# A change to a kernel

A Trainium2 kernel in raw Bass. Each change is traced through the code before it is run; then its result is given, and at the end why.

## The inputs

From the reference program:

~~~python
D_MODEL = 1024
BATCH = 1
SEQ = 512
DEPTH = 2
HEAD_DIM = 64
N_HEADS = D_MODEL // HEAD_DIM
N_MIXERS = 4
GROUP_HEADS = N_HEADS // N_MIXERS
GROUP_WIDTH = GROUP_HEADS * HEAD_DIM
D_FF = 4 * D_MODEL
NORM_EPS = 1e-6
Q_BLOCK = 128
NEG_INF = -1e30
FORCE = 1e30
TINY = 1e-30
N_BUCKETS = 32
MAX_DISTANCE = 128
N_BIAS_HEADS = 3 * GROUP_HEADS
MOBA_BLOCK = 256
MOBA_TOPK = 3
MOBA_Q_CHUNK = 64
NSA_KV_DIM = HEAD_DIM
CMP_LEN = 32
CMP_STRIDE = 16
CMP_HIDDEN = 256
SLC_LEN = 64
SLC_TOPN = 4
WINDOW = 512
DIFF_HALF = HEAD_DIM // 2
SPLIT_SIZES = ((GROUP_WIDTH,) * 3
               + (GROUP_WIDTH,) * 3
               + (GROUP_WIDTH,)
               + (NSA_KV_DIM,) * 6
               + (3 * GROUP_HEADS,)
               + (GROUP_WIDTH,) * 3)
D_IN = sum(SPLIT_SIZES)
D_FF_2 = 2816
D_POOL = 256
POOL_WINDOWS = (2, 4, 8, 16)
POOL_GROUP = D_POOL // len(POOL_WINDOWS)
D_CONV = 256
CONV_WIDTH = 3
NA_HEADS = 8
NA_HEAD_DIM = 64
D_NA = NA_HEADS * NA_HEAD_DIM
def setup_inputs(seed=0):
    out = dict(first_inputs(seed))
    for name, value in second_inputs(seed + 1).items():
        if name != "x":
            out[name + "_2"] = value
    return out
def setup_inputs(seed=0):
    import zlib
    import numpy as np
    out = dict(_drawn_inputs(seed))
    spreads = {}
    factors = {'cmp_pos_k': 23.094,
     'cmp_pos_v': 3.044,
     'diff_lambda': 15.2,
     'pool_scale_2': 3.249,
     'rpb_2': 64.0}
    for name, (base, spread) in spreads.items():
        noise = np.random.default_rng([zlib.crc32(name.encode()), seed]).standard_normal(out[name].shape)
        drawn = base * np.exp(spread * noise) if base else spread * noise
        out[name] = jnp.asarray(drawn.astype(out[name].dtype))
    for name, factor in factors.items():
        out[name] = (out[name] * factor).astype(out[name].dtype)
    return out
~~~

## The kernel

This version passes the check below. Parts that the changes do not touch are left out, as marked.

~~~python
import math
from collections import namedtuple
from contextlib import ExitStack
import numpy as np
import concourse.bass as bass
from concourse import mybir
ALU = mybir.AluOpType
ACT = mybir.ActivationFunctionType
AX = mybir.AxisListType
F32 = mybir.dt.float32
F32R = mybir.dt.float32r
P = 128
# ... lines 13 to 20 left out
PAIRS = HEADS // 2
# ... lines 22 to 106 left out
UNITS = [Unit("nsa", pair, pair, t, branch) for pair in range(PAIRS) for t in range(NT) for branch in range(2)]
UNITS += [Unit("stick", 2 + pair, pair, t, 0) for pair in range(PAIRS) for t in range(NT)]
UNITS += [Unit("diff", 4 + pair, pair, t, hh) for pair in range(PAIRS) for hh in range(2) for t in range(NT)]
UNITS += [Unit("moba", 6 + pair, pair, t, 0) for pair in range(PAIRS) for t in range(NT)]
N_UNITS = len(UNITS)
N_STEPS = N_UNITS + 3
STAGES_A = 8
FIRST = [min(u for u, x in enumerate(UNITS) if x.stage == stage) for stage in range(STAGES_A)]
LAST = [max(u for u, x in enumerate(UNITS) if x.stage == stage) for stage in range(STAGES_A)]
CHUNK = [4, 5, 0, 1, 6, 7, 2, 3]
STICKS = range(FIRST[2], LAST[3] + 1)
RING = 4
def ring_slot(u):
    if u < STICKS.start:
        return u % RING
    if u in STICKS:
        return 1 + (u - STICKS.start) % (RING - 1)
    return (0, 3, 1, 2)[(u - STICKS.stop) % RING]
SLOT_OF = [ring_slot(u) for u in range(N_UNITS)]
HELD_BY = [max([v for v in range(u) if SLOT_OF[v] == SLOT_OF[u]], default=None) for u in range(N_UNITS)]
LOGITS_HELD = max(u for u in range(STICKS.start) if SLOT_OF[u] == 0)
# ... lines 128 to 140 left out
MAPS1 = NORMS1 = TRS1 = 2 * N_UNITS
def columns(**widths):
    at, out = 0, {}
# ... lines 144 to 152 left out
def emit(nc, x_in, weights, const_in, bucket_in, par1_in, par2_in, table_in, rpb_in, out):
    with ExitStack() as ctx:
        def sb(name, shape, dtype=F32):
            return ctx.enter_context(nc.sbuf_tensor(name, shape, dtype))
        def sem(name):
            return ctx.enter_context(nc.semaphore(name))
# ... lines 159 to 203 left out
        ring = cut(2 * RING * SEQ).rearrange("p (b s) -> p b s", b=2 * RING)
        score, prob = ring[:, 0:2, :], ring[:, 2:2 * RING, :]
# ... lines 206 to 233 left out
        def logits_of(u):
            return logits[(u - FIRST[2]) % 2]
# ... lines 236 to 239 left out
        def tiles_of(unit):
            return (unit.t + 1) * P
# ... lines 242 to 268 left out
        h1v = sb("h1v", [P, 2, HEADS, CMP_PAD])
        vc_diag = sb("vc_diag", [P, GROUP])
        cmp_bias = sb("cmp_bias", [P, NT, HEADS, CMP_PAD])
        cmp_mask = sb("cmp_mask", [P, NT, HEADS, CMP_PAD])
        pc = sb("pc", [P, NT, HEADS, CMP_PAD])
        pcg = sb("pcg", [P, NT, HEADS, CMP_PAD])
        beats = score[:, 0, :].rearrange("p (b n) -> p b n", b=2)
        centre_row = sb("centre_row", [1, SEQ], F32R)
        ones_row = sb("ones_row", [1, P], F32R)
        tab33 = sb("tab33", [N_BUCKETS + 1, 12])
        def bank(name):
            return ctx.enter_context(nc.psum_tensor(name, [P, SEQ], F32))
        acc = [bank("acc0"), bank("acc1")]
        scp = [bank("score0"), bank("score1")]
        trp = [bank("trans0"), bank("trans1")]
        outp, spare = bank("outp"), bank("spare")
        w_loaded = [sem(f"w_loaded{s}") for s in range(SLOTS)]
        pieces_done = sem("pieces_done")
        evacuated = [sem("evacuated0"), sem("evacuated1")]
        const_rest = sem("const_rest")
        const_loaded, x_loaded, table_loaded = sem("const_loaded"), sem("x_loaded"), sem("table_loaded")
        par_loaded, rpb_loaded = sem("par_loaded"), sem("rpb_loaded")
        split_done, high_done = sem("split_done"), sem("high_done")
        op_raw, op_hi, op_lo = sem("op_raw"), sem("op_hi"), sem("op_lo")
        last_squared = sem("last_squared")
        centre_summed, centre_ready, centre_out, first_centred = (
            sem("centre_summed"), sem("centre_ready"), sem("centre_out"), sem("first_centred"))
        squares_added, ln_total, mean_squared, var_ready = (
            sem("squares_added"), sem("ln_total"), sem("mean_squared"), sem("var_ready"))
        hid_ready, relu_ready = sem("hid_ready"), sem("relu_ready")
        bias_stored = sem("bias_stored")
        rows_stored, t5_loaded, stored = sem("rows_stored"), sem("t5_loaded"), sem("stored")
        pe_end, act_end, dve_end, pool_end = sem("pe_end"), sem("act_end"), sem("dve_end"), sem("pool_end")
        x_turned, vec_ready, vec_copied, tab_set, zeroed = (sem("x_turned"), sem("vec_ready"), sem("vec_copied"),
                                                            sem("tab_set"), sem("zeroed"))
        scaled_hi, scaled_lo, out_done = sem("scaled_hi"), sem("scaled_lo"), sem("out_done")
        squared, summed, rstd_ready = sem("squared"), sem("summed"), sem("rstd_ready")
        chunk_squared, square_added = sem("chunk_squared"), sem("square_added")
        stat_ready, ln_stat_ready = sem("stat_ready"), sem("ln_stat_ready")
        ln_summed, ln_squared, ln_var, ln_rstd, ln_scaled = (
            sem("ln_summed"), sem("ln_squared"), sem("ln_var"), sem("ln_rstd"), sem("ln_scaled"))
        lam_dots, lam_exps = sem("lam_dots"), sem("lam_exps")
        v_ready = sem("v_ready")
        v_turned, v_copied = sem("v_turned"), sem("v_copied")
        bias_loaded = [None if a is None else sem(f"bias_loaded{n}") for n, a in enumerate(stage_bias)]
        bias_ready = sem("bias_ready")
# ... lines 315 to 321 stand in the diff
        ns_turned, ns_keys, blocks_ready, hid_sq, hid_poly, hid_exp, gelu_ready = (
            sem("ns_turned"), sem("ns_keys"), sem("blocks_ready"), sem("hid_sq"),
            sem("hid_poly"), sem("hid_exp"), sem("gelu_ready"))
        cmp_kv, cmp_copied, cmp_scores, cmp_shift, cmp_exp, pc_ready, pc_turned, pc_copied, imp_ready = (
            sem("cmp_kv"), sem("cmp_copied"), sem("cmp_scores"), sem("cmp_shift"), sem("cmp_exp"),
            sem("pc_ready"), sem("pc_turned"), sem("pc_copied"), sem("imp_ready"))
        gate_exp = sem("gate_exp")
        silu_ready = sem("silu_ready")
        pooled, pool_mm = sem("pooled"), sem("pool_mm")
        pair_read = sem("pair_read")
        out_turned, out_copied = sem("out_turned"), sem("out_copied")
        def big_pad(n, wide):
            return big[:, n * wide:(n + 1) * wide]
        block = ctx.enter_context(nc.Block())
        def settle(eng, *waits):
            waits = [(s, eng.compute_val(value)) for s, value in waits]
            eng.wait_ge(const_loaded, 16)
            for s, value in waits:
                eng.wait_ge(s, value)
        def begin(eng, stage):
            settle(eng, *[(end, stage) for end in (pe_end, act_end, dve_end, pool_end)])
        def finish(eng, end):
            eng.drain().then_inc(end, 1)
        @block.sync
        def _(sp):
            first = CONST["neg_rows"][1]
            sp.dma_start(const[:, 0:first], const_in[:, 0:first]).then_inc(const_loaded, 16)
            sp.dma_start(space[:, 0:2 * NT, :].rearrange("p (t h) s -> p t (h s)", t=NT),
                         x_in.rearrange("(t p) d -> p t d", p=P)).then_inc(x_loaded, 16)
            def piece(offset, width, slot, split):
                if split is not None:
                    sp.wait_ge(split_done, split)
                sp.dma_start(wraw[:, slot, 0:width], bass.AP(weights.tensor, offset, [[width, P], [1, width]])
                             ).then_inc(w_loaded[slot], 16)
            size = P * PIECE
            for s in range(SLOTS):
                piece(s * size, PIECE, s, None)
            sp.dma_start(const[:, first:], const_in[:, first:]).then_inc(const_rest, 16)
            with sp.Fori(1, DEPTH * ROUNDS1) as r:
                for s in range(SLOTS):
                    piece(r * (SLOTS * size) + s * size, PIECE, s, r * SLOTS + s - SLOTS + 1)
            ffn = []
            for n, r_gu in zip(PARTS2, R_GU):
                ffn += [(r_gu, PIECE), (R_DOWN, n * P)]
            runs = ffn + [(NA_PIECES // SLOTS + R_OUT, PIECE)] + ffn
            layer_size = sum(k * SLOTS * P * w for k, w in runs)
# ... lines 368 to 380 left out
        def _(pe):
# ... lines 382 to 438 left out
            def norm(n, rnd):
                keep_warm(rnd, 12)
                settle(pe, (stat_ready, n))
# ... lines 442 to 444 left out
            def layer_norm(m, rnd):
                keep_warm(rnd, 8)
                settle(pe, (ln_total, m * 2 + 1))
                pe.matmul(scp[0][:, :], ones, stat, start=True, stop=True).then_inc(ln_summed, 1)
                settle(pe, (ln_total, m * 2 + 2))
# ... lines 450 to 465 left out
            def attention(layer):
# ... lines 467 to 526 left out
                settle(pe, (hid_out, layer + 1))
# ... lines 528 to 570 left out
                def scores(u):
                    x = UNITS[u]
                    width = tiles_of(x)
# ... lines 574 to 590 left out
                def turn(u):
                    x = UNITS[u]
# ... lines 593 to 596 left out
                    for b in range(1 if x.kind == "diff" else 2):
                        pe.wait_ge(normed, at + (2 * u + 2 if x.kind == "diff" else 2 * u + b + 1))
                        for j in range(x.t + 1):
                            mm = pe.transpose(trp[b][:, j * P:(j + 1) * P],
                                              ring[:, 2 * SLOT_OF[u] + b, j * P:(j + 1) * P], ident)
                        mm.then_inc(transposed, 2 if x.kind == "diff" else 1)
                def values(u):
                    x = UNITS[u]
                    if u == FIRST[x.stage]:
                        if x.kind != "nsa":
                            pe.wait_ge(v_copied, layer * 6 + (x.stage - 1))
                        if x.stage > 0:
                            pe.wait_ge(stage_read, layer * STAGES_A + x.stage)
# ... lines 610 to 651 left out
                for i in range(N_STEPS):
                    if i < N_UNITS:
# ... lines 654 to 657 left out
                    elif halves > 0:
# ... lines 659 to 665 left out
                    if 2 <= i < N_UNITS + 2:
# ... lines 667 to 699 left out
            def neighbourhood(layer):
# ... lines 701 to 716 left out
                def turn(u):
                    n = NA_TILES[u % NT][1]
                    for hh in range(2):
                        pe.wait_ge(normed, nb + (2 * u + hh + 1))
# ... lines 721 to 760 left out
                for i in range(2):
                    settle(pe, (pooled, layer * 2 + i + 1))
# ... lines 763 to 804 left out
            with pe.Fori(0, DEPTH) as layer:
# ... lines 806 to 809 left out
                settle(pe, (stat_ready, layer * 2 + 1))
# ... lines 811 to 847 left out
        def _(act):
# ... lines 849 to 864 left out
            def centred_squares(m, gp):
                act.wait_ge(centre_summed, m + 1)
                copy(centre_row[:, :], scp[0][0:1, :], -1.0 / P).then_inc(centre_ready, 1)
                for k in range(NC):
                    if k < 2:
                        act.wait_ge(first_centred, m + 1)
                    else:
                        settle(act, (evacuated[k % 2], gp + (k // 2 + 1)), (squares_added, m * (NC - 1) + (k - 1)))
# ... lines 873 to 893 left out
            def attention(layer):
                at = layer * MAPS1
                done = layer * (ROUNDS1 * SLOTS)
                def high_for(n):
                    slot = n % SLOTS
                    settle(act, (w_loaded[slot], layer * (ROUNDS1 * 16) + (n // SLOTS * 16 + 32)),
                           (pieces_done, done + (n + 1)))
                    copy(wH[:, slot, :], wraw[:, slot, :]).then_inc(high_done, 1)
                def out_of(name):
# ... lines 903 to 907 left out
                    elif name[0] in "qk":
# ... lines 909 to 912 left out
                    elif name[0] == "p":
# ... lines 914 to 979 left out
                act.wait_ge(pc_turned, layer * 2 + 2)
                copy(pcT, trp[0][:, :]).then_inc(pc_copied, 1)
                out_of("q2")
                high_for(A_AT["q2"])
                load_stage_bias(1)
                def exponential(u):
                    x, pb = UNITS[u], 2 * SLOT_OF[u]
                    width = tiles_of(x)
                    if x.kind == "stick":
                        act.wait_ge(transposed, at + 2 * (HELD_BY[u] + 1))
                        act.wait_ge(biased, at + (2 * u + 2))
                        t = ring[:, pb:pb + 2, 0:width]
                        act.activation(t, logits_of(u)[:, :, 0:width], ACT.Abs)
                        act.drain()
                        act.activation(t, t, ACT.Exp, scale=-1.0)
                        act.drain()
                        act.activation(t, t, ACT.Ln, bias=one_col).then_inc(exped, 2)
                        return
                    for b in range(2):
                        m = (2 * u + b) % STATS
                        act.wait_ge(biased, at + (2 * u + b + 1))
                        a = ring[:, pb + b, 0:width]
                        act.activation(a, a, ACT.Exp, bias=negmax[:, m:m + 1], scale=-1.0,
                                       accum_out=denom[:, m:m + 1]
                                       ).then_inc(exped, 1)
                def stick_weights(u):
                    x, pb = UNITS[u], 2 * SLOT_OF[u]
                    t = ring[:, pb:pb + 2, 0:tiles_of(x)]
                    act.wait_ge(sb_arg, layer * (PAIRS * NT) + (u - FIRST[2] + 1))
                    act.activation(t, t, ACT.Exp).then_inc(normed, 2)
                def turned_out(u):
                    x = UNITS[u]
                    width = tiles_of(x)
                    if u >= 1:
                        act.wait_ge(pv_done, at + 2 * u)
                    for b in range(1 if x.kind == "diff" else 2):
                        act.wait_ge(transposed, at + (2 * u + 2 if x.kind == "diff" else 2 * u + b + 1))
                        copy(probT[:, b, 0:width], trp[b][:, 0:width]).then_inc(pt_ready, 2 if x.kind == "diff" else 1)
                def mix_high(n):
                    k = MIX_ORDER[n]
                    if n == 0:
                        act.wait_ge(pieces_done, done + R_ATT * SLOTS)
                    if k in (6, 7):
                        act.wait_ge(df_done, layer * PAIRS + (k - 5))
                    else:
                        act.wait_ge(stage_read, layer * STAGES_A + (CHUNK.index(k) + 1))
                    copy(opH[:, k, :], mixT[:, k, :]).then_inc(mix_hi, 1)
# ... lines 1027 to 1036 stand in the diff
                            high_for(A_AT[name])
                    for core in range(2, 6):
                        if i == PIECE_STEP.get(f"v{core}", -2) + 3:
                            values_by_key(core)
                    for stage, step in ((4, 17), (5, 25), (6, 33), (7, 41)):
                        if i == step:
                            load_stage_bias(stage)
                    if i == 4:
                        act.wait_ge(lam_dots, layer + 1)
                        act.activation(lam2, lam_tmp, ACT.Exp).then_inc(lam_exps, 1)
                    for pair in range(PAIRS):
                        if i == LAST[4 + pair] + 4:
                            act.wait_ge(stage_read, layer * STAGES_A + (5 + pair))
                            act.activation(rows[:, 0, :], mixT[:, 6 + pair, :], ACT.Square).then_inc(df_sq, 1)
                        if i == LAST[4 + pair] + 6:
                            act.wait_ge(df_sum, layer * PAIRS + pair + 1)
                            power(rows[:, 1, :], spare[:, :], 1.0 / HEAD, lam_eps, df_rstd)
                    for n, step in enumerate(HIGH_STEP):
                        if i == step:
                            mix_high(n)
                    for y, step in enumerate(HALF_STEP):
                        if i == step + 1 and closes_piece(y):
                            high_for(R_ATT * SLOTS + half_from(y) // NC)
                mix_high(NC - 1)
                for y, step in enumerate(HALF_STEP):
                    if step + 1 >= N_STEPS and closes_piece(y):
                        high_for(R_ATT * SLOTS + half_from(y) // NC)
                gps = layer * GPS1 + (GP_SETUP + 12 + NC // 2)
                for k in range(NC):
                    settle(act, (evacuated[k % 2], gps + (k // 2 + 1)))
                    act.activation(scaledH[:, k, :], xT[:, k, :], ACT.Copy, scale=p1("norm_mlp")[:, k:k + 1]
                                   ).then_inc(scaled_hi, 1)
                    if k >= 3:
                        settle(act, (square_added, layer * (NC - 1) + (k - 2)))
                    act.activation(stat if k == 0 else chunk_squares[:, k % 2, :], xT[:, k, :], ACT.Square
                                   ).then_inc(chunk_squared, 1)
                    if (k + 1) * OUT_B // NC > k * OUT_B // NC:
                        high_for(R_ATT * SLOTS + OUT_A + k * OUT_B // NC)
                finish(act, act_end)
            def neighbourhood(layer):
                mb = layer * (2 * NA_UNITS) + DEPTH * MAPS1
                tb = layer * (2 * NA_UNITS) + DEPTH * TRS1
                def out_of(n):
                    name = NA_ORDER[n]
                    act.wait_ge(pieces_done, layer * (ROUNDS2 * SLOTS) + ((ROUND_B2 + ROUND_NA) * SLOTS + n + 1))
                    q, kk, _ = na_qkv(int(name[1]))
# ... lines 1083 to 1087 left out
                    elif name[0] == "k":
                        copy(kk.rearrange("p (c r) -> p r c", r=GRID_H), by_row).then_inc(done, 1)
                    elif name[0] == "v":
# ... lines 1091 to 1097 left out
                def exponential(u):
                    width = NA_KEYS[u % NT]
                    for hh in range(2):
# ... lines 1101 to 1104 left out
                        act.activation(prob[:, m % 4, 0:width], score[:, hh, 0:width], ACT.Exp,
                                       bias=negmax[:, m % STATS:m % STATS + 1], scale=-1.0,
                                       accum_out=denom[:, m % STATS:m % STATS + 1]).then_inc(exped, 1)
                def turned_out(u):
                    width = NA_KEYS[u % NT]
                    for hh in range(2):
                        if u >= 1:
                            act.wait_ge(pv_done, tb + (2 * u))
                        act.wait_ge(transposed, tb + (2 * u + hh + 1))
                        copy(probT[:, hh, 0:width], trp[hh][:, 0:width]).then_inc(pt_ready, 1)
                out_of(0)
                out_of(1)
                for i in range(NA_STEPS):
# ... lines 1118 to 1123 left out
                    if 1 <= i <= NA_UNITS:
                        turned_out(i - 1)
# ... lines 1126 to 1131 left out
            def ffn(stage, rounds, count, m, at, which):
                def gate(r, j, src):
                    settle(act, (pieces_done, r * SLOTS + rounds * SLOTS + 2 * j + 1),
# ... lines 1135 to 1179 left out
            with act.Fori(0, DEPTH) as layer:
# ... lines 1181 to 1188 left out
                with act.Fori(0, PARTS1) as part:
                    gps = layer * GPS1 + part * GP_PART1 + (GP_SETUP + GP_MLP)
                    for j in range(PART):
                        settle(act, (evacuated[j % 2], gps + (j // 2 + 1)))
                        act.activation(hidH[:, j, :], evac[:, j % 2, :], ACT.Square).then_inc(relu_ready, 1)
                settle(act, (evacuated[1], layer * GPS1 + (GPS1 + GP_SETUP)))
# ... lines 1195 to 1230 left out
        def _(dve):
# ... lines 1232 to 1240 left out
            def low_parts(src, n):
                for k in range(NC):
                    settle(dve, (op_hi, n * NC + k + 1))
# ... lines 1244 to 1251 left out
            def add_centred(rounds, m, scale):
                for d in range(NC):
                    add_tile(rounds, d // SLOTS, d % SLOTS, scale)
                    if d == 2:
                        dve.drain()
                        dve.wait_ge(centre_out, m + 1)
                        for k in range(2):
                            ins = dve.tensor_tensor(xT[:, k, :], scp[1][:, :], xT[:, k, :], ALU.add)
# ... lines 1260 to 1264 left out
                    if d == 2:
                        dve.wait_ge(ln_squared, m * NC + 2)
                        dve.tensor_tensor(square_sum, chunk_squares[:, 0, :], chunk_squares[:, 1, :], ALU.add
# ... lines 1268 to 1272 left out
                dve.tensor_tensor(stat, stat, xT[:, NC - 1, :], ALU.add).then_inc(ln_total, 1)
                add_square(m, NC - 1, ln_total)
            def add_square(m, k, done=None):
                dve.drain()
                dve.wait_ge(ln_squared, m * NC + (k + 1))
                dve.tensor_tensor(square_sum, square_sum, chunk_squares[:, k % 2, :], ALU.add
                                  ).then_inc(done or squares_added, 1)
            def layer_norm(m, which, at):
                gains = [p2("ln_g")[:, which * NC + k:which * NC + k + 1] for k in range(NC)]
                biases = [p2("ln_b")[:, which * NC + k:which * NC + k + 1] for k in range(NC)]
                def centre(k):
                    dve.scalar_tensor_tensor(xT[:, k, :], scp[0][:, :], -1.0 / D_MODEL, xT[:, k, :], ALU.mult, ALU.add)
# ... lines 1285 to 1301 left out
                for k in range(NC):
                    settle(dve, (op_hi, at * NC + k + 1))
                    dve.scalar_tensor_tensor(opL[:, k, :], xT[:, k, :], biases[k], opH[:, k, :].bitcast(F32),
                                             ALU.add, ALU.subtract).then_inc(op_lo, 1)
# ... lines 1306 to 1310 left out
            def attention(layer):
# ... lines 1312 to 1318 left out
                def build_blocks():
                    settle(dve, (evacuated[0], gp + 1))
                    src = side[:, 0, :]
                    dve.tensor_tensor(blocks[:, :, 0:N_CMP],
                                      bass.AP(src.tensor, src.offset, [list(src.ap[0]), [1, CMP_LEN], [CMP_STRIDE, N_CMP]]),
                                      p1("pos").unsqueeze(2).to_broadcast([P, CMP_LEN, N_CMP]), ALU.add)
# ... lines 1325 to 1336 left out
                def compressed_bias():
                    settle(dve, (t5_loaded, layer * 16 + 16))
# ... lines 1339 to 1352 left out
                dve.tensor_scalar(gates, gates, 1.0, None, ALU.add)
# ... lines 1354 to 1362 left out
                dve.tensor_scalar(g, g, 0.044715, 1.0, ALU.mult, ALU.add)
# ... lines 1364 to 1366 left out
                dve.tensor_scalar(g, g, 1.0, None, ALU.add)
# ... lines 1368 to 1383 left out
                dve.tensor_tensor(flat(pcg), trp[0][:, :].rearrange("p (a n) -> p a n", n=CMP_PAD)[:, :, 0:N_CMP],
                                  flat(cmp_bias), ALU.add)
# ... lines 1386 to 1388 left out
                dve.tensor_tensor(flat(pcg), flat(pcg), spread(cmax), ALU.subtract).then_inc(cmp_shift, 1)
                split_for(A_AT["k1"])
                dve.wait_ge(cmp_exp, layer + 1)
                dve.tensor_tensor(flat(pc), flat(pc), flat(cmp_mask), ALU.mult)
                dve.drain()
                dve.tensor_reduce(csum, flat(pc), AX.X, ALU.add)
                dve.drain()
                dve.tensor_scalar(csum, csum, TINY, None, ALU.max)
                dve.drain()
                dve.reciprocal(csum, csum)
                dve.drain()
                dve.tensor_tensor(flat(pc), flat(pc), spread(csum), ALU.mult).then_inc(pc_ready, 1)
                dve.drain()
                dve.tensor_tensor(pcg[:, :, :, 0:N_CMP].rearrange("p t h n -> p (t h) n"), flat(pc),
                                  gates_of(0), ALU.mult).then_inc(pc_ready, 1)
                split_for(A_AT["v2"])
                dve.wait_ge(imp_ready, layer + 1)
                dve.tensor_tensor(imp, scp[0][:, 0:NT * N_SLC].rearrange("p (t j) -> p t j", t=NT),
                                  c("past").rearrange("p (t j) -> p t j", t=NT), ALU.mult)
                dve.drain()
                dve.tensor_tensor(imp, imp, c("force").rearrange("p (t j) -> p t j", t=NT), ALU.add)
                dve.drain()
                shape = [P, NT, N_SLC, N_SLC]
                mine, other = imp.unsqueeze(3).to_broadcast(shape), imp.unsqueeze(2).to_broadcast(shape)
                more = beats[:, 0, :].rearrange("p (t j i) -> p t j i", t=NT, j=N_SLC)
                same = beats[:, 1, :].rearrange("p (t j i) -> p t j i", t=NT, j=N_SLC)
                dve.tensor_tensor(more, other, mine, ALU.is_gt)
                dve.tensor_tensor(same, other, mine, ALU.is_equal)
                dve.drain()
                dve.tensor_tensor(beats[:, 1, :].rearrange("p (t j) -> p t j", t=NT),
                                  beats[:, 1, :].rearrange("p (t j) -> p t j", t=NT),
                                  c("earlier").unsqueeze(1).to_broadcast([P, NT, N_SLC * N_SLC]), ALU.mult)
                dve.drain()
                dve.tensor_tensor(beats[:, 0, :], beats[:, 0, :], beats[:, 1, :], ALU.add)
                dve.drain()
                dve.tensor_reduce(rank, more, AX.X, ALU.add)
                dve.drain()
                dve.tensor_scalar(sel_neg, rank, float(SLC_TOPN), NEG, ALU.is_ge, ALU.mult)
                dve.drain().then_inc(sel_done, 1)
                split_for(A_AT["q2"])
                def add_bias(u):
                    x = UNITS[u]
                    width = tiles_of(x)
                    for b in range(2):
                        m = (2 * u + b) % STATS
                        waits = [(scores_ready, at + (2 * u + b + 1))]
# ... lines 1435 to 1442 stand in the diff
                            continue
                        if x.kind == "nsa" and x.part == 0:
                            waits.append((sel_ready, layer * (2 * PAIRS * NT) + (2 * (x.pair * NT + x.t) + b + 1)))
                            bias = sel_bias[:, b, 0:width]
                        else:
# ... lines 1448 to 1453 stand in the diff
                        dve.tensor_tensor_reduce(ring[:, 2 * SLOT_OF[u] + b, 0:width], scp[b][:, 0:width], bias, -1.0, 3e38,
                                                 ALU.add, ALU.min, negmax[:, m:m + 1]).then_inc(biased, 1)
                def weigh(u):
                    x, pb = UNITS[u], 2 * SLOT_OF[u]
                    width = tiles_of(x)
                    dve.wait_ge(exped, at + (2 * u + 2))
                    if x.kind == "stick":
                        t = ring[:, pb:pb + 2, 0:width]
                        z = logits_of(u)[:, :, 0:width]
                        dve.scalar_tensor_tensor(t, z, 0.0, t, ALU.max, ALU.add)
                        dve.drain()
                        for hh in range(2):
# ... lines 1466 to 1475 stand in the diff
                    dve.drain()
                    dve.reciprocal(recip[:, col], denom[:, col])
                    dve.drain()
                    if x.kind == "nsa":
                        first = (1 + x.part) * HEADS + x.pair * 2
                        dve.tensor_tensor(recip[:, col], recip[:, col], gates[:, x.t, first:first + 2], ALU.mult)
                        dve.drain()
                    if x.kind == "diff":
                        dve.tensor_tensor(recip[:, col], recip[:, col], lam_pair, ALU.mult)
                        dve.drain()
                        one, two = ring[:, pb, 0:width], ring[:, pb + 1, 0:width]
                        dve.tensor_scalar(two, two, recip[:, m + 1:m + 2], None, ALU.mult)
                        dve.drain()
                        dve.scalar_tensor_tensor(one, one, recip[:, m:m + 1], two, ALU.mult, ALU.subtract
                                                 ).then_inc(normed, 2)
                        return
                    for b in range(2):
                        a = ring[:, pb + b, 0:width]
                        dve.tensor_scalar(a, a, recip[:, m + b:m + b + 1], None, ALU.mult).then_inc(normed, 1)
                def heads_of(stage):
                    dve.wait_ge(pv_done, at + 2 * (LAST[stage] + 1))
                    dve.tensor_scalar(mixT[:, CHUNK[stage], :], outp[:, :], 1.0, None, ALU.mult
                                      ).then_inc(stage_read, 1)
                def lam_products():
                    lv = p1("lam").rearrange("p (a b d) -> p a b d", a=2, b=2)
                    dve.tensor_tensor(lam_prod.rearrange("p (a d) -> p a d", a=2), lv[:, :, 0, :], lv[:, :, 1, :], ALU.mult)
                    dve.drain()
                    dve.tensor_reduce(lam_tmp, lam_prod.rearrange("p (a d) -> p a d", a=2), AX.X, ALU.add
                                      ).then_inc(lam_dots, 1)
                def lam_factors():
                    dve.wait_ge(lam_exps, layer + 1)
                    dve.scalar_tensor_tensor(lam_one, lam2[:, 0:1], p1("lam_init")[:, 0:1], lam2[:, 1:2], ALU.add,
                                             ALU.subtract)
                    dve.drain()
                    dve.scalar_tensor_tensor(lam_scale, lam_one, -1.0, lam_one, ALU.mult, ALU.max)
                    dve.drain()
                    dve.tensor_scalar(lam_scale, lam_scale, 1.0, None, ALU.max)
                    dve.drain()
                    dve.reciprocal(lam_scale, lam_scale)
                    dve.drain()
                    dve.tensor_tensor(lam_one, lam_one, lam_scale, ALU.mult)
                    dve.tensor_scalar(lam_eps, lam_scale, lam_scale, NORM_EPS, ALU.mult, ALU.mult)
                    dve.tensor_tensor(subln, p1("subln"), p1("lam_init")[:, 1:2], ALU.mult)
                def mix_low(n):
                    k = MIX_ORDER[n]
                    dve.wait_ge(mix_hi, layer * NC + (n + 1))
                    dve.tensor_tensor(opL[:, k, :], mixT[:, k, :], opH[:, k, :].bitcast(F32), ALU.subtract
                                      ).then_inc(mix_lo, 1)
                def add_group(group):
# ... lines 1525 to 1529 left out
                    dve.tensor_tensor(xT[:, d, :], acc[m % 2][:, :], xT[:, d, :], ALU.add).then_inc(evacuated[m % 2], 1)
                def scaled_low(k):
                    settle(dve, (scaled_hi, layer * NC + (k + 1)))
# ... lines 1533 to 1535 left out
                for i in range(N_STEPS):
                    if i < N_UNITS:
                        add_bias(i)
                    if 1 <= i <= N_UNITS:
# ... lines 1540 to 1582 left out
            def neighbourhood(layer):
# ... lines 1584 to 1591 left out
                def add_bias(u):
# ... lines 1593 to 1596 left out
                    for hh in range(2):
                        m = 2 * u + hh
                        waits = [(scores_ready, mb + (m + 1))]
                        if hh == 0:
                            waits.append((bias_ready, layer * (3 * NA_PAIRS) + (3 * pair + part + 1)))
                        if u >= 1:
                            waits.append((exped, mb + (m - 1)))
                        settle(dve, *waits)
                        to, src = (a.rearrange("p (k r) -> p k r", r=GRID_H)
                                   for a in (score[:, hh, 0:NA_KEYS[t]], scp[hh][:, 0:NA_KEYS[t]]))
                        dve.tensor_tensor_reduce(to, src, bias[:, hh, :, 0:n].rearrange("p r k -> p k r"), -1.0, 3e38,
                                                 ALU.add, ALU.min, negmax[:, m % STATS:m % STATS + 1]
                                                 ).then_inc(biased, 1)
                def normalise(u):
                    m = 2 * u
                    col = slice(m % STATS, m % STATS + 2)
                    dve.wait_ge(exped, mb + (m + 2))
# ... lines 1614 to 1617 left out
                    for hh in range(2):
                        a = prob[:, (m + hh) % 4, 0:NA_KEYS[u % NT]]
                        dve.tensor_scalar(a, a, recip[:, (m + hh) % STATS:(m + hh) % STATS + 1], None, ALU.mult
                                          ).then_inc(normed, 1)
# ... lines 1622 to 1626 left out
                def convolve(i):
# ... lines 1628 to 1638 left out
                    for k in (1, 2):
                        dve.scalar_tensor_tensor(y, z[:, k:k + SEQ], w[:, k:k + 1], y, ALU.mult, ALU.add)
# ... lines 1641 to 1658 left out
            def add_tile(rounds, r, j, scale):
# ... lines 1660 to 1662 left out
                if scale is None:
                    ins = dve.tensor_tensor(x, acc[j % 2][:, :], x, ALU.add)
                else:
                    ins = dve.scalar_tensor_tensor(x, x, scale, acc[j % 2][:, :], ALU.mult, ALU.add)
# ... lines 1667 to 1726 left out
            with dve.Fori(0, DEPTH) as layer:
# ... lines 1728 to 1733 left out
                with dve.Fori(0, PARTS1) as part:
                    rounds = layer * ROUNDS1 + part * R_PART1 + ROUND_MLP
                    tiles = layer * (PARTS1 * PART) + part * PART
                    for j in range(PART):
                        waits = [(pieces_done, rounds * SLOTS + (j + 1)), (rstd_ready, layer * 2 + 2)]
                        if j >= 2:
                            waits.append((relu_ready, tiles + (j - 1)))
                        settle(dve, *waits)
# ... lines 1742 to 1770 left out
        def _(pool):
            def add_squares(layer, gp):
                for k in range(NC - 1):
                    settle(pool, (evacuated[k % 2], gp + (k // 2 + 1)))
# ... lines 1775 to 1778 left out
                    if k > 0:
                        pool.tensor_tensor(stat, stat, to, ALU.add)
                settle(pool, (last_squared, layer + 1))
                pool.drain()
                pool.tensor_tensor(stat, stat, last_square, ALU.add)
                pool.drain().then_inc(stat_ready, 1)
            def add_centred(stage, m, gp):
                begin(pool, stage)
                settle(pool, (first_centred, m + 1))
                pool.tensor_tensor(stat, xT[:, 0, :], xT[:, 1, :], ALU.add)
                for k in range(2, NC - 1):
                    settle(pool, (evacuated[k % 2], gp + (k // 2 + 1)))
                    pool.drain()
                    pool.tensor_tensor(stat, stat, xT[:, k, :], ALU.add)
                pool.drain().then_inc(ln_stat_ready, 1)
                finish(pool, pool_end)
            def window_means(i):
                border = max(POOL_WINDOWS)
                wide = SEQ + 2 * border
                space4 = mixT[:, 0:4, :].rearrange("p i s -> p (i s)")
                pads = [space4[:, n * wide:(n + 1) * wide] for n in range(3)]
                for pad in pads:
                    pool.memset(pad, 0.0)
                pool.drain()
                pool.tensor_copy(pads[0][:, border:border + SEQ], side[:, i, :])
                pool.drain()
                at, done = 0, 0
                for w in POOL_WINDOWS[0:2 * i + 2]:
                    lo, hi = (1, 0) if w == 2 else (w // 4, w // 4)
                    to = 1 if at != 1 else 2
                    span = slice(border // 2, wide - border // 2)
                    pool.tensor_tensor(pads[to][:, span], pads[at][:, span.start - lo:span.stop - lo],
                                       pads[at][:, span.start + hi:span.stop + hi], ALU.add)
                    pool.drain()
                    at = to
                    if w in POOL_WINDOWS[2 * i:2 * i + 2]:
                        g = slice(HEAD * done, HEAD * (done + 1))
                        pool.tensor_tensor(pcT[g], pads[at][g, border:border + SEQ],
                                           c("inv_count")[g, i * SEQ:(i + 1) * SEQ], ALU.mult)
                        pool.drain()
                        pool.tensor_tensor(side[g, i, :], pcT[g], side[g, i, :], ALU.subtract)
                        done += 1
                pool.drain().then_inc(pooled, 1)
            finish(pool, pool_end)
            with pool.Fori(0, DEPTH) as layer:
                stage = layer * STAGES1 + 1
                begin(pool, stage + ST_ATT)
                settle(pool, (rstd_ready, layer * 2 + 1))
                pool.memset(blkL[:, :, :].bitcast(F32), 0.0).then_inc(low_cleared, 1)
                at = layer * MAPS1
                settle(pool, (sel_done, layer + 1))
                for u, x in enumerate(UNITS):
                    if x.kind != "nsa" or x.part == 1:
                        continue
                    width = tiles_of(x)
                    for hh in range(2):
                        waits = []
                        if u == FIRST[x.stage] and hh == 0:
                            waits.append((bias_loaded[x.stage], layer * 16 + 16))
                        if u >= 2:
                            waits.append((biased, at + (2 * (u - 2) + hh + 1)))
                        settle(pool, *waits)
                        pool.tensor_tensor(
                            sel_bias[:, hh, 0:width].rearrange("p (j k) -> p j k", k=SLC_LEN),
# ... lines 1843 to 1848 stand in the diff
                    pool.tensor_tensor(stat, stat, chunk_squares[:, k % 2, :], ALU.add).then_inc(square_added, 1)
                    pool.drain()
                pool.drain().then_inc(stat_ready, 1)
                finish(pool, pool_end)
                begin(pool, stage + ST_MLP)
                add_squares(layer, gps + (GPS1 - NC // 2))
                finish(pool, pool_end)
            finish(pool, pool_end)
            with pool.Fori(0, DEPTH) as layer:
                stage = layer * STAGES2 + ST_B2
                gps = layer * GPS2 + GP_B2
                add_centred(stage + ST_FFN1, layer * 3, gps + (GP_FFN - NC // 2))
                begin(pool, stage + ST_NA)
                settle(pool, (rpb_loaded, layer * 16 + 16))
                mb = layer * (2 * NA_UNITS) + DEPTH * MAPS1
                gp = layer * GPS2 + (GP_B2 + GP_NA)
                for pair in range(NA_PAIRS):
                    for to, cols, mask, last in ((first_bias, slice(NA_COLS, NA_REACH), "mask_first", 0),
                                                 (inner_bias, slice(0, NA_REACH), "mask_inner", 2),
                                                 (last_bias, slice(0, NA_EDGE), "mask_last", 3)):
                        if pair > 0:
                            pool.wait_ge(biased, mb + 2 * ((pair - 1) * NT + last + 1))
                        for hh in range(2):
                            rel = rpb_raw[:, pair * 2 + hh]
                            pool.tensor_tensor(to[:, hh], rel[:, :, cols],
                                               c(mask).unsqueeze(1).to_broadcast(list(to[:, hh].shape)), ALU.add)
                        pool.drain().then_inc(bias_ready, 1)
                    if pair >= 2:
                        n = NA_AT[f"s{pair - 2}"]
                        settle(pool, (evacuated[n % 2], gp + (n // 2 + 1)))
                        window_means(pair - 2)
                finish(pool, pool_end)
                add_centred(stage + ST_OUT2, layer * 3 + 1, gps + GP_OUT2)
                add_centred(stage + ST_FFN2, layer * 3 + 2, gps + (GPS2 - NC // 2))
def _bucket(n):
    exact = N_BUCKETS // 2
    nf = np.maximum(n, 1).astype(np.float32)
    large = exact + (np.log(nf / np.float32(exact)) / np.float32(math.log(MAX_DISTANCE / exact))
                     * np.float32(N_BUCKETS - exact)).astype(np.int32)
    return np.where(n < exact, n, np.minimum(large, N_BUCKETS - 1))
def _constants():
    a = np.zeros((P, CONST_W), np.float32)
    def put(name, v):
        lo, hi = CONST[name]
        a[:v.shape[0], lo:hi] = v.reshape(v.shape[0], -1)
    p, m = np.arange(P)[:, None], np.arange(SEQ)[None]
# ... lines 1895 to 1923 left out
def _pieces(inputs):
    out = []
    def put(w):
        k = w.shape[0] // P
        out.append(w.reshape(k, P, P).transpose(1, 0, 2).reshape(-1))
    g = inputs
    sizes = (GROUP,) * 7 + (HEAD,) * 6 + (3 * HEADS,) + (GROUP,) * 3
    at = np.concatenate([[0], np.cumsum(sizes)]).tolist()
    for l in range(DEPTH):
# ... lines 1933 to 1940 left out
        for name in A_ORDER:
            n = int(name[-1]) if name[-1].isdigit() else 0
            if name[0] == "C":
                out.append(both[:, n * per:(n + 1) * per].reshape(-1))
            elif name[0] == "p":
                put(cols(6, n))
            elif name in ("c", "s", "w"):
                put(cols(7 + 2 * "csw".index(name), 0))
            elif name == "g":
# ... lines 1950 to 1954 left out
        for order in (MIX_ORDER[0:OUT_A], MIX_ORDER[OUT_A:]):
            tiles = [w_out[k * P:(k + 1) * P, d * P:(d + 1) * P] for d in range(NC) for k in order]
            for n in range(0, len(tiles), NC):
                out.append(np.stack(tiles[n:n + NC], 1).reshape(-1))
# ... lines 1959 to 1983 left out
    out.append(np.zeros(SLOTS * P * PIECE, np.float32))
# ... lines 1985 to 2010 left out
        at = (RPB_PAD - 1 + (np.arange(NA_HEADS) * RPB_H * RPB_W)[None, :, None, None]
              + ((GRID_H - 1 - row)[:, None, None, None] + np.arange(GRID_H)[None, None, :, None]) * RPB_W
              - col[:, None, None, None] + np.arange(NA_REACH)[None, None, None, :])
# ... lines 2014 to 2042 left out
~~~

## The check

Each version is built for the chip and then run in the instruction-level simulator with its race detector on. The run must end, and the outputs must be finite and agree with the reference within bounds. A version can fail by a data race, a semaphore race, a deadlock, NaN or inf, wrong values, a read of memory that it has not written, or a refusal by the build. The simulator fills memory that was never written with NaN and refuses most reads of bytes that still belong to an earlier tile. The race detector takes semaphore waits and drains, with what follows from them, as order. Queue order serves between TensorE's matmuls and transposes, except in the row-tile case below; on another engine it does not order a compute instruction's write after an earlier compute instruction's read, whatever the distance. It also counts as data races, when nothing orders them, two engines on one PSUM bank and 32-partition quadrant, reads included; two matmuls from different row tiles of one tiling mode into one bank and quadrant; and two Pool instructions in which different Q7 cores both read or both write the same 16 partitions, the cores being counted from each operand's start partition. A wait on an engine's compute instruction covers its earlier compute instructions. Most reads of SBUF or PSUM bytes last written under another tensor's name are refused, padding included.

## Change 1, to the kernel above

~~~diff
--- before.py
+++ after.py
@@ -315,7 +315,7 @@
         scores_ready, biased, exped, normed = sem("scores_ready"), sem("biased"), sem("exped"), sem("normed")
         sel_done, sel_ready = sem("sel_done"), sem("sel_ready")
         transposed, pt_ready, pv_done = sem("transposed"), sem("pt_ready"), sem("pv_done")
-        sb_arg, stage_read = sem("sb_arg"), sem("stage_read")
+        sb_sums, sb_arg, stage_read = sem("sb_sums"), sem("sb_arg"), sem("stage_read")
         df_sq, df_sum, df_rstd, df_done = sem("df_sq"), sem("df_sum"), sem("df_rstd"), sem("df_done")
         mix_hi, mix_lo = sem("mix_hi"), sem("mix_lo")
         hid_out, hid_turned, low_cleared = sem("hid_out"), sem("hid_turned"), sem("low_cleared")
@@ -1027,10 +1027,10 @@
                 for i in range(N_STEPS):
                     if i < N_UNITS:
                         exponential(i)
+                    if 2 <= i < N_UNITS + 2:
+                        turned_out(i - 2)
                     if 1 <= i <= N_UNITS and UNITS[i - 1].kind == "stick":
                         stick_weights(i - 1)
-                    if 2 <= i < N_UNITS + 2:
-                        turned_out(i - 2)
                     for name in STREAM:
                         if i == PIECE_STEP[name] + 1:
                             out_of(name)
@@ -1435,8 +1435,8 @@
                         if x.kind == "stick":
                             if u == STICKS.start:
                                 waits.append((transposed, at + 2 * (LOGITS_HELD + 1)))
-                            else:
-                                waits.append((exped, at + (2 * u - 2)))
+                            elif u >= STICKS.start + 2:
+                                waits.append((sb_arg, layer * len(STICKS) + (u - STICKS.start - 1)))
                             settle(dve, *waits)
                             dve.tensor_tensor(logits_of(u)[:, b, 0:width], scp[b][:, 0:width],
                                               c("strict")[:, SEQ - width:SEQ], ALU.add).then_inc(biased, 1)
@@ -1448,6 +1448,8 @@
                             bias = t5_cols(stage_bias[x.stage], x.part if x.kind == "diff" else b, x.t)
                             if u == FIRST[x.stage] or x.kind == "nsa" and u == FIRST[x.stage] + 1:
                                 waits.append((bias_loaded[x.stage], layer * 16 + 16))
+                        if u == STICKS.stop:
+                            waits.append((sb_arg, layer * len(STICKS) + len(STICKS) - 1))
                         if HELD_BY[u] is not None:
                             waits.append((transposed, at + 2 * (HELD_BY[u] + 1)))
                         settle(dve, *waits)
@@ -1466,10 +1468,10 @@
                             a = ring[:, pb + hh, 0:width]
                             dve.tensor_tensor_scan(a[:, ::-1], one_row[:, 0:width], a[:, ::-1], 0.0,
                                                    ALU.mult, ALU.subtract)
-                        dve.drain()
-                        dve.tensor_tensor(t, t, z, ALU.add).then_inc(sb_arg, 1)
-                        dve.drain()
+                        dve.drain().then_inc(sb_sums, 1)
                         return
+                    if u == STICKS.stop:
+                        dve.wait_ge(normed, at + 2 * STICKS.stop)
                     m = (2 * u) % STATS
                     col = slice(m, m + 2)
                     dve.tensor_scalar(denom[:, col], denom[:, col], TINY, None, ALU.max)
@@ -1843,6 +1845,10 @@
                             stage_bias[x.stage][:, hh, SEQ - width:SEQ].rearrange("p (j k) -> p j k", k=SLC_LEN),
                             sel_neg[:, x.t, 0:width // SLC_LEN].unsqueeze(2).to_broadcast([P, width // SLC_LEN, SLC_LEN]),
                             ALU.add).then_inc(sel_ready, 1)
+                for u in STICKS:
+                    t = ring[:, 2 * SLOT_OF[u]:2 * SLOT_OF[u] + 2, 0:tiles_of(UNITS[u])]
+                    settle(pool, (sb_sums, layer * len(STICKS) + (u - STICKS.start + 1)))
+                    pool.tensor_tensor(t, t, logits_of(u)[:, :, 0:tiles_of(UNITS[u])], ALU.add).then_inc(sb_arg, 1)
                 gps = layer * GPS1 + GP_SETUP
                 for k in range(1, NC):
                     settle(pool, (chunk_squared, layer * NC + (k + 1)))
~~~

### Trace

1. The diff, hunk by hunk.
 - Semaphores: a new `sb_sums`.
 - ACT loop: `turned_out(i - 2)` moves ahead of `stick_weights(i - 1)`.
 - DVE `add_bias`, stick branch: the `exped` wait becomes a `sb_arg` wait, and only from the third stick on.
 - DVE `add_bias`, ring branch: at `STICKS.stop` an extra `sb_arg` wait.
 - DVE `weigh`: the add of `z`, its increment and the drain after it go. The drain before it increments `sb_sums`. The first unit after the sticks waits on `normed`.
 - Pool: a loop over `STICKS` adds the logits into ring slots and increments `sb_arg`.

2. Numbers. The lists give nsa units 0..15, stick 16..23, diff 24..39 and moba 40..47 (PAIRS 2, NT 4), so `len(STICKS)` is 8, equal to `PAIRS * NT` in the unchanged ACT wait. MAPS1 is 96. Stick slots are 1,2,3,1,2,3,1,2. Units 24..27 take slots 0,3,1,2, last held by 12, 21, 22, 23. `LOGITS_HELD` is 12.

3. Where do the two logits buffers lie? Their definition is left out. The wait on `LOGITS_HELD` says one of them is ring slot 0. In the old order step 24 runs `add_bias(24)`, which writes slot 0, before `weigh(23)`, which reads the logits of index 1. As the old version passes, slot 0 must be index 0, whose last user is unit 22.

4. Pool's new chain, first trip. DVE `weigh(16)` waits `exped` at+34, does max-and-add, drains, scans both heads, then `dve.drain().then_inc(sb_sums, 1)` gives 1. Pool waits `sb_sums` 1 and runs `pool.tensor_tensor(t, t, logits_of(u)..., ALU.add)`, giving `sb_arg` 1. ACT waits `layer*8 + 1` before Exp on the same slot. Middle, u = 20: 5 everywhere. Last, u = 23: 8. In layer 1 all start from 8. The drain covers both scans, so Pool reads finished sums. Each slot byte is written under the ring's name first.

5. Is the operand legal on Pool? It is an fp32 elementwise add with SBUF operands, no PSUM, all starting at partition 0, so each core keeps its own 16 partitions. The Trainium skill's GPSIMD page warns that consecutive Pool instructions are no barrier between cores; here no core reads another core's partitions. Slot reuse, units 16 and 19 in slot 1: Pool(16) → `sb_arg` → ACT → `normed` → PE transpose → `transposed` 34, awaited by ACT `exponential(19)` → `exped` → DVE → `sb_sums` 4 → Pool(19). Closed.

6. Does Pool still read logits when DVE overwrites them? Unit u reuses u-2's buffer. The new wait is `u - 16 - 1`: u = 18 waits 1 (unit 16), u = 20 waits 3 (unit 18), u = 23 waits 6 (unit 21). All exact. ACT's read of the old logits is covered too, because `weigh(u-2)` waited `exped` before its sums. DVE's own `z` read is followed by a drain inside `weigh`.

7. Does u = 17 lose an order? It used to wait `exped` at+32, unit 15. On DVE, `weigh(15)` at step 16 waits exactly at+32, and `add_bias(17)` runs at step 17. The removed wait was already implied.

8. Slot 0 after the sticks: `add_bias(24)` waits `sb_arg` `layer*8 + 7`, which is unit 22, the last reader of index 0. ACT's and DVE's reads of that buffer precede that increment. The index 1 buffer is read by Pool up to count 8. ACT passes 8 in `stick_weights(23)`, PE passes `normed` 48 after it and DVE passes it in `weigh(24)`, so a later reuse from any of these is ordered. Units 25..27 reuse slots 3, 1, 2 behind `transposed` of 21, 22, 23, which follow Pool's adds.

9. Is `normed` a semaphore race, having two incrementing engines? Into the sticks: DVE's unit 15 increments (31, 32) precede `weigh(16)`'s drain, hence Pool, hence ACT's first +2 to 34. Out of them: DVE's unit 24 increment comes after `dve.wait_ge(normed, at + 2 * STICKS.stop)`, at+48, which only ACT's unit 23 increment completes. PE's waits inside the sticks, 2u+b+1, see only ACT's increments. `sb_arg` now has Pool alone and `sb_sums` DVE alone.

10. Does the ACT swap or the new DVE wait close a cycle? At step 17 `turned_out(15)` needs `transposed` 32 and `pv_done` 30, both resting on DVE's `weigh(15)` and earlier PE work. At step 20 `turned_out(18)` needs `transposed` 38, hence `normed` 38, which ACT gave at step 19, and `pv_done` 36 (units up to 17). Nothing there needs `stick_weights(19)`, unless an unseen PE line does so ahead of `turn(18)`; the printed lines show none. Even a turn one unit per step ahead would be served, since its predecessor was transposed a step earlier.

11. At `weigh(24)`, DVE step 25, `normed` 48 needs ACT step 24: `exponential(24)`, `turned_out(22)`, `stick_weights(23)`. `add_bias(24)` and `weigh(23)` are behind DVE already, so `biased` and `sb_sums` 8 are given. `add_bias(25)` has met `scores_ready` for unit 25, so PE has passed step 24. Pool needs only `sb_sums`. No cycle appears.

12. Is Pool late or blocked? Its nsa loop ends with units that wait `biased` of earlier nsa units, all given before the sticks need Pool. The work following, `chunk_squared`, is needed only after the mix. Pool's loop uses `ring`, `logits_of` and `tiles_of`, all defined in the outer scope, with `settle` as elsewhere. One extra semaphore is small growth; the full total cannot be formed.

13. Values: the same add, in fp32, of the same operands with the same width. `tiles_of(UNITS[u])` is the width DVE and ACT use.

14. Weighing. The riskiest new access is Pool's read of slot 0 as logits of unit 22 against `add_bias(24)`; the line `waits.append((sb_arg, layer * len(STICKS) + len(STICKS) - 1))` closes it. The next, the hand-over of `normed`, is closed by the wait in `weigh`. No fault was found; left-out PE lines remain a small doubt. The forecast is a pass.

Verdict before the run: it passes the check (chance of passing: 88 in 100).

### Result

The version passed the check. It also gave the right result on a Trainium2 chip.

## Why change 1 passed

A near version failed with a semaphore race:

~~~text
SemaphoreRace: PE (I-2284) waits for semaphore $172 normed >= 47, which can be met by Activation (I-8985) (incremented it to 48) and also by DVE (I-11489) (incremented it to 50): on hardware the wait may pass after either.
~~~

From that version to this one:

~~~diff
--- before.py
+++ after.py
@@ -1471,4 +1471,6 @@
                         dve.drain().then_inc(sb_sums, 1)
                         return
+                    if u == STICKS.stop:
+                        dve.wait_ge(normed, at + 2 * STICKS.stop)
                     m = (2 * u) % STATS
                     col = slice(m, m + 2)
~~~

The place most easily broken is `normed`, which Activation raises for stick units (`then_inc(normed, 2)`) and DVE for the others. PE waits for unit 23 at 2·23+0+1 = 47. In layer 0 Activation's unit 23 takes the count from 46 to 48, and DVE's unit 24 takes it from 48 to 50. If DVE's increment is ordered neither after Activation's nor after PE's wait, it could come first, lift 46 to 48 and release PE while unit 23's weights are unfinished.

The line that keeps it right is `dve.wait_ge(normed, at + 2 * STICKS.stop)`: at+48 needs Activation's unit 23 increment, so DVE's can only follow. The near version lacks just this line and the `if` over it, and its message names that pair: PE waiting for 47, Activation reaching 48, DVE reaching 50. The rule, that a wait must not be satisfiable by an increment ordered neither after the wait nor after the increments it counts, comes from the check and the message.

The kernel before the change passed without the line. Likely its order came from Activation running `stick_weights(23)` before `turned_out(22)`. The change swaps those two calls. The PE lines are left out, so this stays likely.

The logits are kept by the `sb_arg` waits in `add_bias`, the last at count 7, unit 22.

The trace in hindsight. Step 9 decided it: it asked whether `normed`, with two incrementing engines, could be raced and closed it with the wait at at+48, the one line whose absence fails the near version. Step 14 put the logits overwrite first and this hand-over second; both closures hold. Steps 10 and 11 worked around left-out PE lines, and step 3 inferred that slot 0 is logits index 0 from the old version's pass. The result settles the open doubt about a cycle through PE, in the simulator and, since the result was right there, on the chip run.

To carry over. When a change reorders or moves work on a semaphore that two engines increment in turn, check at each hand-over that the second engine's first increment comes after the first engine's last, or after the waits that count that last one, or that the waiter has already waited for a compute instruction that the first engine issues after that last one, since the old order may have rested on the calls that were swapped.
